# A change to a kernel

A Trainium2 kernel in Tile. Each change is traced through the code before it is run; then its result is given, and at the end why.

## The inputs

From the reference program:

~~~python
D_MODEL = 1024
BATCH = 1
SEQ = 256
DEPTH = 2
N_A = DEPTH // 2
N_B = DEPTH - N_A
HEAD_DIM = 64
CHUNK = 128
N_SG = 12
SG_WIDTH = N_SG * HEAD_DIM
DIL_PAIRS = ((128, 1), (512, 4), (2048, 16))
HEADS_PER_DIL = 4
N_DIL_HEADS = HEADS_PER_DIL * len(DIL_PAIRS)
DIL_Q_WIDTH = N_DIL_HEADS * HEAD_DIM
DIL_OUT_WIDTH = HEADS_PER_DIL * HEAD_DIM
N_MEM = 256
MEM_HEADS = 4
MEM_WIDTH = MEM_HEADS * HEAD_DIM
N_EXPERTS = 16
N_EXPERT_GROUPS = 4
EXPERTS_PER_GROUP = N_EXPERTS // N_EXPERT_GROUPS
TOP_K = 2
D_EXPERT = 1024
MOE_BLOCK = 128
ALPHA = (2 * DEPTH) ** 0.25
BETA = (8 * DEPTH) ** -0.25
LN_EPS = 1e-5
ATT_SCALE = 1.0 / math.sqrt(HEAD_DIM)
RET_HEADS = 8
RET_DK = 64
RET_DV = 128
RET_CHUNK = 128
RET_THETA = 10000.0
DSA_HEADS = 8
DSA_DIM = 64
ROT_DIM = DSA_DIM // 4
ROPE_THETA = 500000.0
IDX_HEADS = 4
IDX_DIM = 64
TOPK_MAX = 256
Q_BLOCK = 128
RWKV_HEADS = 8
RWKV_DIM = 64
DECAY_LORA = 64
AAA_LORA = 64
GATE_LORA = 128
RWKV_GN_EPS = 64e-5
D_FF = 2816
RMS_EPS = 1e-6
def setup_inputs(seed=0):
    out = dict(first_inputs(seed))
    for name, value in second_inputs(seed + 1).items():
        if name != "x":
            out[name + "_2"] = value
    return out
def setup_inputs(seed=0):
    import zlib
    import numpy as np
    out = dict(_drawn_inputs(seed))
    spreads = {}
    factors = {'sg_ln_g': 7.659,
     'sg_ln_b': 3.231,
     'norm_ffa_2': 2.7,
     'rwkv_w2_2': 8.0,
     'rwkv_a0_2': 2.848,
     'rwkv_k_k_2': 26.378,
     'rwkv_k_a_2': 5.21,
     'rwkv_ln_w_2': 16.819,
     'rwkv_ln_b_2': 23.986,
     'norm_ffb_2': 4.198,
     'norm_final_2': 22.842}
    for name, (base, spread) in spreads.items():
        noise = np.random.default_rng([zlib.crc32(name.encode()), seed]).standard_normal(out[name].shape)
        drawn = base * np.exp(spread * noise) if base else spread * noise
        out[name] = __import__('jax').numpy.asarray(drawn.astype(out[name].dtype))
    for name, factor in factors.items():
        out[name] = (out[name] * factor).astype(out[name].dtype)
    return out
~~~

## The kernel

This version passes the check below. Parts that the changes do not touch are left out, as marked.

~~~python
import math
from contextlib import ExitStack
import numpy as np
import concourse.bacc as bacc
import concourse.bass as bass
import concourse.tile as tile
from concourse import mybir
from concourse.bass_utils import run_bass_kernel_spmd
F32 = mybir.dt.float32
F32R = mybir.dt.float32r
BF = mybir.dt.bfloat16
I32 = mybir.dt.int32
# ... lines 13 to 42 left out
    same = (p[:, None, None] // 32 == c4[None, :, None])
# ... lines 44 to 66 left out
    o = 0
    for k, v in parts.items():
        off[k] = (o, v.shape[1])
        o += v.shape[1]
    table = np.ascontiguousarray(np.concatenate([v for v in parts.values()], 1).astype(f))
    lg = np.log(f(1.0) - f(2.0) ** (f(-5.0) - np.arange(8, dtype=f))).astype(f)
    rel = (np.arange(256)[None, :] - p[:, None]).astype(f)
    dec = np.where(rel[:, None, :] >= 0, np.exp(lg[None, :, None] * np.maximum(rel, 0)[:, None, :]), 0.0)
    dec = (dec * 0.125).astype(f).reshape(128, 2048)
    return table, off, np.ascontiguousarray(np.concatenate([dec, einit], 1))
class Env:
    pass
def mm3(nc, out, L, R, first, last, skip=False):
    (lh, ll), (rh, rl) = L, R
    seq = ((lh, rh), (lh, rl), (ll, rh))
    for i, (a, b) in enumerate(seq):
        m = nc.tensor.matmul(out, a, b, start=first and i == 0, stop=last and i == 2, skip_group_check=skip)
    return m
def bc(ap, axis, n):
    shape = list(ap.shape)
    idx = [slice(None)] * axis + [None] + [slice(None)] * (len(shape) - axis)
    shape.insert(axis, n)
    return ap[tuple(idx)].to_broadcast(shape)
def setup(ctx, tc, I, off):
    e = Env()
    e.tc, e.nc, e.I, e.off = tc, tc.nc, I, off
    nc = tc.nc
    P = lambda n, b, **k: ctx.enter_context(tc.tile_pool(name=n, bufs=b, **k))
    e.pool = P
    e.k = P("consts", 1)
    ident = e.k.tile([128, 128], F32, name="ident")
    nc.gpsimd.dma_start(ident, I["cst"][:, :128])
    e.c = {"ident": ident}
    e.ones = e.k.tile([128, 128], F32, name="ones")
    nc.vector.memset(e.ones, 1.0)
    e.eps = P("edge", 1, side="right").tile([128, 56], F32, name="eps")[:, :4]
    for i, v in enumerate((1e-6, 64e-5, 1e-5, -0.5 * E05)):
        nc.vector.memset(e.eps[:, i:i + 1], v)
    e.ahead, e.chain = 20000, 8000
    e.tail, e.first = (), None
    return e
def setup2(ctx, e):
    P = lambda n, b: ctx.enter_context(e.tc.tile_pool(name=n, bufs=b, reuse_waits="tile"))
    e.per = P("per", 1)
    e.w2 = [P("mw", 3), P("mwhl", 3), P("mwlo", 2)]
    ncol = e.I["cst"].shape[1] - 128
    e.cst = e.per.tile([128, ncol], F32, name="cst")
    e.c.update({k: e.cst[:, o - 128:o - 128 + w] for k, (o, w) in e.off.items() if k != "ident"})
    e.vec = e.per.tile([128, L2, NVEC], F32, name="vec")
    with e.tc.high_priority(offset=2 * e.ahead):
        e.nc.scalar.dma_start(e.vec, e.I["vecs"])
    e.half = e.per.tile([128, L2, 16], F32, name="half")
    e.less = e.per.tile([128, L2, 18], F32, name="less")
    e.gf = e.per.tile([128, D], F32, name="gf")
def constants2(e):
    e.nc.sync.dma_start(e.cst, e.I["cst"][:, 128:])
    e.nc.sync.dma_start(e.gf, bcast_row(e.I["norm_final_2"], D))
    with behind(e, e.begun):
        o = VOFF["w0"]
        e.nc.vector.tensor_scalar(e.half, e.vec[:, :, o:o + 16], 0.5, None, op0=OP.mult)
        m, k = VOFF["mu"], VOFF["k_a"] - VOFF["w0"]
        for q, x in ((e.less[:, :, 0:14], e.vec[:, :, m:m + 14]), (e.less[:, :, 14:18], e.half[:, :, k:k + 4])):
            e.nc.vector.tensor_scalar(q, x, -1.0, 1.0, op0=OP.mult, op1=OP.add)
def open_x(e, stack=None):
    e.xs = stack or ExitStack()
    p = e.xs.enter_context(e.tc.tile_pool(name="x2", bufs=1, side="right", reuse_waits="tile"))
    e.xT = p.tile([128, KD, T], F32, name="xT")
def scopes(e, kind):
    e.stack = ExitStack()
    P = lambda n, b: e.stack.enter_context(e.tc.tile_pool(name=n, bufs=b, reuse_waits="tile"))
    if kind == "ffn":
        banks(e, bank=4, sbank=2, ubank=2)
        e.rings = [e.w2, [P("fw", 3), P("fwhl", 2), P("fwlo", 3)]]
        e.act = P("fact", 2)
        e.s1 = P("fs1", 6)
        e.s2 = P("fs2", 4)
        e.s4 = P("fs4", 2)
    elif kind == "mix":
        banks(e, bank=3, abank=3, sbank=2)
        e.rings = [e.w2]
# ... lines 147 to 153 stand in the diff
    e.b4 = lambda: e.pb4.tile([128, 1024], F32, name="b4", tag="b4")
    e.y4 = lambda: e.pb4.tile([128, 4, T], F32R, name="y4", tag="b4")
    e.u1 = lambda: e.pu1.tile([128, 256], F32, name="u1")
    e.u2 = lambda: e.pu2.tile([128, 512], F32, name="u2")
    e.t4 = lambda: e.s4.tile([128, 1024], F32, name="t4")
def banks(e, **n):
    for nm, k in n.items():
        p = e.stack.enter_context(e.tc.tile_pool(name="ps" + nm, bufs=k, space=PSUM, reuse_waits="tile"))
        setattr(e, nm, lambda p=p, nm=nm: p.tile([128, 512], F32, name=nm))
def vcol(e, l, name, i):
    o = VOFF[name] + i
    return e.vec[:, l, o:o + 1]
def hcol(e, l, name, i):
    o = VOFF[name] - VOFF["w0"] + i
    return e.half[:, l, o:o + 1]
def ccol(e, l, name, i):
    o = {"mu": 0, "k_a": 14}[name] + i
    return e.less[:, l, o:o + 1]
def chunk(e, src, after=(), moving=False):
    nc = e.nc
    a = src.shape[1]
    out = []
    with e.tc.high_priority(offset=e.ahead):
        for i in range(2):
            pw, ph, pl = e.rings[i % len(e.rings)]
            w = pw.tile([128, 1024], F32, name="w")
            d = nc.sync.dma_start(w.rearrange("p (a b) -> p a b", a=a // 2), src[:, i * (a // 2):(i + 1) * (a // 2)])
            hi, lo = [turned(q, 1024, n, 32 if moving else 0) for q, n in ((ph, "whi"), (pl, "wlo"))]
            c = nc.scalar.copy(hi, w)
            with behind(e, after):
                m = nc.vector.tensor_sub(lo, w, hi.bitcast(F32))
            e.tail = (d, c, m)
            h3, l3 = [q.rearrange("p (a b) -> p a b", a=a // 2) for q in (hi, lo)]
            out += [(h3[:, k], l3[:, k]) for k in range(a // 2)]
    return out
def behind(e, tail):
    st = ExitStack()
    for i in tail:
        st.enter_context(e.tc.issue_after(i.ins))
    return st
def cols(e, wv, c0, n=256, moving=False):
    return chunk(e, wv[:, :, c0:c0 + n], (), moving)
def col(q, k):
    return q[k] if isinstance(q, list) else q[:, k]
def proj_T(e, u, h, c0=0, bank=None):
    pb = (bank or e.sbank)().rearrange("p (j t) -> p j t", j=2)
    n = len(u)
    for k in range(n):
        for j in range(2):
            mm3(e.nc, pb[:, j], [q[:, c0 + j * 128:c0 + (j + 1) * 128] for q in u[k]], [col(q, k) for q in h],
                k == 0 and j == 0, k == n - 1, skip=True)
    return pb
def proj_N(e, u, h):
    pb = e.sbank().rearrange("p (t f) -> p t f", t=2)
    n = len(u)
    for k in range(n):
        for t in range(2):
            mm3(e.nc, pb[:, t], [col(q, k)[:, t * 128:(t + 1) * 128] for q in h], u[k],
                k == 0 and t == 0, k == n - 1, skip=True)
    return pb
def rms_row(e, cols=False, bank=None):
    nc = e.nc
    s1 = e.t1()
    part = [e.t1(), e.t1()]
    for i in range(2):
        sq = e.t4()
        nc.scalar.activation(sq.rearrange("p (k t) -> p k t", k=4), e.xT[:, 4 * i:4 * i + 4], AF.Square)
        nc.vector.tensor_reduce(part[i], sq.rearrange("p (k t) -> p t k", k=4), axis=AX.X, op=OP.add)
    nc.vector.tensor_add(s1, part[0], part[1])
    pb = (bank or e.bank)()
    nc.tensor.matmul(pb[:, :T], e.ones, s1, start=True, stop=True)
    rs = e.t1()
    nc.scalar.activation(rs, pb[:, :T], AF.Sqrt, bias=e.eps[:, 0:1], scale=1.0 / D)
    nc.vector.reciprocal(rs, rs)
    if not cols:
        return rs
    pc = e.bank()
    for t in range(2):
        nc.tensor.transpose(pc[:, t * 128:(t + 1) * 128], rs[:, t * 128:(t + 1) * 128], e.c["ident"])
    rc = e.act.tile([128, 2], F32, name="rc2")
# ... lines 234 to 261 left out
def ffn(e, l, name, wi, wo):
# ... lines 263 to 266 left out
    acc = [e.bank() for _ in range(4)]
# ... lines 268 to 323 left out
def ret_stream(e, l, h, rc, g):
    nc, I = e.nc, e.I
# ... lines 326 to 332 left out
    Y = e.b4().rearrange("p (t f) -> p t f", t=2)
# ... lines 334 to 339 left out
def retention(e, l, g, src, yh, yl):
    nc, I = e.nc, e.I
    ident = e.c["ident"]
    qk, V, Y = src
    Y = Y.rearrange("p t (h v) -> p t h v", h=4)
# ... lines 345 to 348 left out
    kp = [e.u2().rearrange("p (a t) -> p a t", a=2) for _ in range(2)]
# ... lines 350 to 393 left out
    for c in range(2):
        for j in range(2):
            cur = (c, j, scores(c, j))
            if prev:
                values(*prev)
            prev = cur
# ... lines 400 to 410 left out
def dsa_stream(e, l, h, rc):
    nc, I = e.nc, e.I
    wv = I["w_in_2"][l].rearrange("(k p) f -> p k f", p=128)
    nat = [e.b4() for _ in range(2)]
# ... lines 415 to 426 left out
def dsa(e, l, src, yh, yl):
    nc, I = e.nc, e.I
# ... lines 429 to 431 left out
    qT = [e.u2().rearrange("p (a t) -> p a t", a=2) for _ in range(2)]
# ... lines 433 to 467 left out
    def select(t):
# ... lines 469 to 486 left out
        for _ in range(8):
# ... lines 488 to 507 left out
    def attend(t, a, lg):
# ... lines 509 to 519 left out
        for j in range(2):
            for kt in range(t + 1):
                nc.tensor.matmul(po[j * 64:(j + 1) * 64, a], V[:, kt], pT[:, kt, j], start=kt == 0, stop=kt == t,
                                 tile_position=(0, 64 * j))
# ... lines 524 to 529 left out
    for t in range(2):
        for a in range(4):
            cur = (t, a, probs(t, a))
            if prev:
                attend(*prev)
            prev = cur
# ... lines 536 to 540 left out
def rwkv_stream(e, l, h, rs, begun):
    nc, I = e.nc, e.I
    big = [e.t4().rearrange("p (a t) -> p a t", a=4) for _ in range(3)]
    lo = e.t2().rearrange("p (a t) -> p a t", a=2)
    sub = {}
    for n, c in enumerate(RW):
# ... lines 547 to 558 left out
def rwkv_front(e, l, sub):
    nc, I = e.nc, e.I
    ident = e.c["ident"]
    wz = e.t4()
# ... lines 563 to 572 left out
    Gs = [e.gs.tile([128, 512], F32, name="gs").rearrange("p (t k f) -> p t k f", t=2, k=2) for _ in range(4)]
# ... lines 574 to 577 left out
    for P in range(4):
# ... lines 579 to 610 left out
        nc.vector.scalar_tensor_tensor(kk, k, vcol(e, l, "k_k", P), pn[:, :256], op0=OP.mult, op1=OP.mult)
        kh = e.t1()
        nc.vector.tensor_scalar(kh, a, 1.0, hcol(e, l, "k_a", P), op0=OP.subtract, op1=OP.mult)
        nc.vector.scalar_tensor_tensor(kh, kh, 1.0, k, op0=OP.add, op1=OP.mult)
        rkp = e.t1()
        nc.vector.scalar_tensor_tensor(rkp, r, vcol(e, l, "r_k", P), kh, op0=OP.mult, op1=OP.mult)
        nc.tensor.matmul(pn[:, 256:], e.c["bones"], rkp, start=True, stop=True)
        bv = e.k1()
        nc.vector.tensor_mul(bv, pn[:, 256:], v)
        RT = e.k1()
        nc.vector.tensor_mul(c8(RT), c8(r), W[:, :, 1:33])
        bt, kt, bh, kh2 = a, kh, e.t1(), rkp
        nc.vector.scalar_tensor_tensor(bt, a, 1.0, kk, op0=OP.add, op1=OP.mult)
        nc.vector.scalar_tensor_tensor(c8(bt), c8(bt), 0.5, Wi, op0=OP.mult, op1=OP.mult)
        AT = kk
        nc.vector.scalar_tensor_tensor(c8(AT), c8(kk), -1.0, W[:, :, 0:32], op0=OP.mult, op1=OP.mult)
        nc.vector.tensor_mul(c8(kt), c8(kh), Wi)
        wc = W[:, :, 32:33].to_broadcast([128, 8, 32])
        nc.vector.tensor_mul(c8(bh), c8(bt), wc)
        nc.vector.tensor_mul(c8(kh2), c8(kt), wc)
        return RT, bv, WC, (AT, bt, kt, bh, kh2)
    def within(P, RT, bv, WC, ops):
        AT, bt, kt, bh, kh2 = ops
        ar = e.t4().rearrange("p (c h a t) -> p c h a t", c=8, h=2, a=2)
        nc.gpsimd.memset(ar, 0.0)
        for hh in range(2):
            ps = slice(hh * 64, (hh + 1) * 64)
            nc.scalar.copy(ar[ps, :, hh, 0], c8(AT)[ps])
            nc.scalar.copy(ar[ps, :, hh, 1], c8(RT)[ps])
        nat = []
        for t in range(2):
            ts = slice(t * 128, (t + 1) * 128)
            pn = e.bank().rearrange("p (a d) -> p a d", a=4)
            for i, q in enumerate((AT, bh, kh2, sub[8 + P])):
                nc.tensor.transpose(pn[:, i], q[:, ts], ident)
            n1, n2 = e.k1(), e.k1()
            nc.scalar.copy(n1, pn[:, 0:2].rearrange("p a d -> p (a d)"))
            nc.scalar.copy(n2, pn[:, 2:4].rearrange("p a d -> p (a d)"))
            nat.append((n1[:, 0:128], n1[:, 128:256], n2[:, 0:128], n2[:, 128:256]))
        pg = e.bank().rearrange("p (t k f) -> p t k f", t=2, k=2)
        for t in range(2):
            for kb, src in enumerate((kt, bt)):
                for c in range(4):
                    ch = 4 * t + c
                    nc.tensor.matmul(pg[32 * c:32 * c + 32, t, kb], src[:, ch * 32:(ch + 1) * 32],
                                     ar[:, ch].rearrange("p h a t -> p (h a t)"), start=True, stop=True,
                                     tile_position=(0, 32 * c))
        nc.scalar.copy(Gs[P], pg)
        for t in range(2):
            for c in range(4):
                dst = lt[c].rearrange("g s t -> s g t")[:, P * 4 + 2 * t:P * 4 + 2 * t + 2, :]
                nc.sync.dma_start(dst, Gs[P][32 * c:32 * c + 32, t, 1].rearrange("p (h a t) -> p h a t", h=2, a=2)[:, :, 0])
        keep[P] = (nat, RT, bv, WC)
    q = [None] * 4
    for P in range(5):
        if P < 4:
            q[P] = scaled(P)
        if P:
            within(P - 1, *q[P - 1])
    return Gs, keep, sgl
def rwkv_back(e, l, front):
    nc, I = e.nc, e.I
    ident = e.c["ident"]
    Gs, keep, sgl = front
    lt, xt = I["lscr"], I["xscr"]
    LX = e.t4()
    ltf = lt.rearrange("c g s t -> (c g) (s t)")
    for hf in range(2):
        nc.sync.dma_start(LX[hf * 64:(hf + 1) * 64], ltf)
    nc.vector.memset(LX[:, 0:1024:33], 1.0)
    LXv = LX.rearrange("p (s t) -> p s t", s=32)
    X = e.t2().rearrange("p (s t) -> p s t", s=16)
    nc.sync.dma_start(X, I["dec"][:, 2048:].rearrange("p (s t) -> p s t", s=16))
    for t in range(1, 32):
        tmp = e.t2().rearrange("p (s t) -> p s t", s=16)[:, :, :t + 1]
        nc.vector.tensor_mul(tmp, X[:, :, :t + 1], bc(LXv[:, :t + 1, t], 1, 16))
        nc.vector.tensor_reduce(X[:, :, t], tmp, axis=AX.X, op=OP.add)
    xtf = xt.rearrange("c g (f s) t -> f (c g) (s t)", f=2)
    for hf in range(2):
        nc.sync.dma_start(xtf[hf], X[hf * 64:(hf + 1) * 64].rearrange("p s t -> p (s t)"))
# ... lines 691 to 699 stand in the diff
    f = lambda q: q.rearrange("p c t -> p (c t)")
    cm = bc(e.c["cmask"], 2, 64)
    heads = [slice(0, 64), slice(64, 128)]
    MT, NA, RpT, Y = [[None, None] for _ in range(4)]
    def masks(t, P):
        an, bn, kn, vn = keep[P][0][t]
        W1 = h2(e.t1())
        nc.gpsimd.tensor_copy(W1[:, 0, 64:128], an[:, 0:64])
        nc.gpsimd.tensor_copy(W1[:, 1, 0:64], an[:, 64:128])
        EK = e.t1().rearrange("p (h c t) -> p h c t", h=2, c=4)
        g = Gs[P][:, t].rearrange("p k (h a t) -> p k h a t", h=2, a=2)
        nc.vector.tensor_mul(EK, bc(g[:, 0, :, 0], 2, 4), bc(m4("m_str"), 1, 2))
        ER = e.t2().rearrange("p (q c t) -> p q c t", q=4, c=4)
        g4 = Gs[P][:, t].rearrange("p k (h a t) -> p (k h) a t", h=2, a=2)
        nc.vector.tensor_mul(ER, bc(g4[:, :, 1], 2, 4), bc(m4("m_inc"), 1, 4))
        bm, vm = [e.t2().rearrange("p (h c d) -> p h c d", h=2, c=4) for _ in range(2)]
        for o, q in ((bm, h2(bn)), (vm, h2(vn))):
            for j in range(2):
                nc.gpsimd.tensor_tensor(o[:, j], bc(q[:, j], 1, 4), cm, op=OP.mult)
        p1 = h2(e.bank()[:, :128])
        for j in range(2):
            nc.tensor.matmul(p1[:, j], f(EK[:, j]), vn[:, heads[j]], start=True, stop=True)
        nc.scalar.copy(W1.rearrange("p h (i d) -> p (h i) d", i=2)[:, 0:4:3], p1)
        return W1, ER, bm, vm
    def solve(t, P, W1):
        EX = e.t1().rearrange("p (h c t) -> p h c t", h=2, c=4)
        nc.vector.tensor_mul(EX, bc(XC[:, 4 * P + 2 * t:4 * P + 2 * t + 2], 2, 4), bc(m4("m_blk"), 1, 2))
        p2 = h2(e.bank()[:, :256])
        for j in range(2):
            nc.tensor.matmul(p2[:, j], f(EX[:, j]), W1[:, j], start=True, stop=True)
        GQ = e.t1()
        nc.scalar.copy(GQ, p2.rearrange("p h d -> p (h d)"))
        return GQ
    def chunks(t, P, ER, bm, vm, GQ):
        if P == 0:
            MT[t] = e.t4().rearrange("p (a c k) -> p a c k", a=4, c=4)
            NA[t] = e.t4().rearrange("p (c a v) -> p c a v", c=4, a=4)
            RpT[t] = e.t2().rearrange("p (a t) -> p a t", a=4)
            Y[t] = e.t2().rearrange("p (a v) -> p a v", a=4)
        nat, RT, bv, WC = keep[P]
        an, bn, kn, vn = nat[t]
        G = (GQ[:, 64:128], GQ[:, 128:192])
        Q = (GQ[:, 0:64], GQ[:, 192:256])
        qm = e.t2().rearrange("p (h c d) -> p h c d", h=2, c=4)
        nc.vector.tensor_mul(qm, bc(GQ.rearrange("p (h d) -> p h d", h=4)[:, 0:4:3], 2, 4), bc(cm, 1, 2))
        bm, vm, qm = [q.rearrange("p h c d -> p h (c d)") for q in (bm, vm, qm)]
        bk = e.bank()
        pr, py = bk[:, 128:256], bk[:, :128]
        for j, js in enumerate(heads):
            nc.tensor.matmul(py[:, js], f(ER[:, 2 + j]), Q[j], start=True, stop=False)
            nc.tensor.matmul(py[:, js], f(ER[:, j]), vn[:, js], start=False, stop=True)
        for j, js in enumerate(heads):
            nc.tensor.matmul(pr[js], G[j], f(ER[:, 2 + j]), start=True, stop=True, tile_position=(0, 64 * j))
        nc.vector.tensor_add(RpT[t][:, P], pr, RT[:, t * 128:(t + 1) * 128])
        nc.scalar.copy(Y[t][:, P], py)
        bk = e.bank()
        pm, pN = bk[:, :256], bk[:, 256:]
        for j, js in enumerate(heads):
            nc.tensor.matmul(pm[js], G[j], bm[:, j], start=True, stop=True, tile_position=(0, 64 * j))
        for j, js in enumerate(heads):
            nc.tensor.matmul(pN[js], bn[:, js], qm[:, j], start=True, stop=False, tile_position=(0, 64 * j))
            nc.tensor.matmul(pN[js], kn[:, js], vm[:, j], start=False, stop=True, tile_position=(0, 64 * j))
        dd = e.t1().rearrange("p (c k) -> p c k", c=4)
        nc.vector.tensor_mul(dd, bc(e.c["id64"], 1, 4), bc(WC[:, 4 * t:4 * t + 4], 2, 64))
        nc.vector.tensor_add(MT[t][:, P], pm.rearrange("p (c k) -> p c k", c=4), dd)
        nc.scalar.copy(NA[t][:, :, P], pN.rearrange("p (c v) -> p c v", c=4))
    q = {}
    def stage(t, P):
        if P < 4:
            q[t, P] = masks(t, P)
        if P:
            W1, ER, bm, vm = q[t, P - 1]
# ... lines 772 to 793 stand in the diff
        nc.vector.tensor_reduce(st[:, 0], y8, axis=AX.X, op=OP.add)
        nc.vector.tensor_scalar(st[:, 0], st[:, 0], 1.0 / 64, None, op0=OP.mult)
        nc.vector.tensor_sub(y8, y8, bc(st[:, 0], 2, 64))
        sq = e.t2().rearrange("p (h d) -> p h d", h=8)
        nc.scalar.activation(sq, y8, AF.Square)
        nc.vector.tensor_reduce(st[:, 1], sq, axis=AX.X, op=OP.add)
        nc.scalar.activation(st[:, 1], st[:, 1], AF.Sqrt, bias=e.eps[:, 1:2], scale=1.0 / 64)
        nc.vector.reciprocal(st[:, 1], st[:, 1])
        nc.vector.tensor_mul(y8, y8, bc(st[:, 1], 2, 64))
        pt = e.bank().rearrange("p (a t) -> p a t", a=4)
        for P in range(4):
            nc.tensor.transpose(pt[:, P], Y[t][:, P], ident)
            nc.scalar.activation(yT[P][:, t * 128:(t + 1) * 128], pt[:, P], AF.Identity, bias=vcol(e, l, "ln_b", P),
                                 scale=vcol(e, l, "ln_w", P))
    for P in range(5):
        stage(0, P)
    stage(1, 0)
    for c in range(4):
# ... lines 812 to 818 stand in the diff
def rwkv_out(e, l, front, yT, yh, yl):
    nc, I = e.nc, e.I
    _, keep, sgl = front
    g2 = e.t2()
    nc.scalar.dma_start(g2, I["rwkv_g2_2"][l])
    for P in range(4):
        bv = keep[P][2]
        nc.vector.tensor_add(yT[P], yT[P], bv)
        pg = e.bank()
        nc.tensor.matmul(pg[:, :256], g2[:, P * 128:(P + 1) * 128], sgl, start=True, stop=True)
        nc.vector.tensor_mul(yT[P], pg[:, :256], yT[P])
        split_act(e, yT[P], yh[:, P], yl[:, P])
def mixer(e, l):
    nc, I = e.nc, e.I
    scopes(e, "mix")
    h = gain_h(e, l, "norm_mix")
    begun = [rwkv_product(e, l, h, n) for n in range(2)]
    with behind(e, e.tail[1:]):
        rs, rc = rms_row(e, cols=True)
    wv = I["w_in_2"][l].rearrange("(k p) f -> p k f", p=128)
    pr = I["p_ret_2"][l].rearrange("(k p) f -> p k f", p=128)
    pd = I["p_dsa_2"][l].rearrange("(k p) f -> p k f", p=128)
    pw = I["p_rwkv_2"][l].rearrange("(k p) f -> p k f", p=128)
    wo = I["w_out_2"][l].rearrange("(k p) f -> p k f", p=128)
    v = lambda q: q.rearrange("p (j t) -> p j t", j=2)
    rs2 = bc(rs, 1, 2)
    def gates(b):
        gb = [e.b4() for _ in range(2)]
        gt = [gb[c // 2][:, 512 * (c % 2):512 * (c % 2) + 512] for c in range(4)]
        for c in range(4):
            pb = proj_T(e, cols(e, wv, GATE0 + b * 1024 + c * 256), h)
            nc.vector.tensor_mul(v(gt[c]), pb, rs2)
            nc.scalar.activation(gt[c], gt[c], AF.Tanh, scale=0.5)
        return gt
    def branch(gt, w, y, n, m):
        for c in range(4):
            if c * 256 % n == 0:
                u = cols(e, w, c * 256, n)
            pb = proj_T(e, u, y, c * 256 % n)
            nc.vector.scalar_tensor_tensor(v(gt[c]), v(gt[c]), 1.0, pb, op0=OP.add, op1=OP.mult)
            if m is not None:
                nc.vector.tensor_add(m[c], m[c], gt[c])
        return m or gt
    xsp = I["xspill"].rearrange("p (k t) -> p k t", k=KD)
    nc.gpsimd.dma_start(xsp, e.xT)
    e.xs.close()
    us = ExitStack()
    e.stack.enter_context(e.tc.tile_pool(name="b4pad", bufs=1)).tile([128, 32], F32, name="b4pad")
    for st, nm, name, n in ((e.stack, "pb4", "b4", 11), (e.stack, "pk", "keep", 24), (e.stack, "gs", "gs", 4),
                            (us, "pu1", "pu1", 2), (us, "pu2", "pu2", 10)):
        setattr(e, nm, st.enter_context(e.tc.tile_pool(name=name, bufs=n, reuse_waits="tile")))
    rw = rwkv_stream(e, l, h, rs, begun)
    gd = gates(1)
    ds = dsa_stream(e, l, h, rc)
    gr = gates(0)
    rt = [ret_stream(e, l, h, rc, g) for g in range(2)]
    with e.tc.high_priority(offset=e.chain):
        front = rwkv_front(e, l, rw)
        yd = [e.y4() for i in range(2)]
        dsa(e, l, ds, *yd)
        yT = rwkv_back(e, l, front)
        yr = [[None, None], [None, None]]
        for g in range(2):
            yr[0][g], yr[1][g] = e.y4(), e.y4()
            retention(e, l, g, rt[g], yr[0][g], yr[1][g])
    yr8 = [[q[k // 4][:, k % 4] for k in range(8)] for q in yr]
    us.close()
    open_x(e)
    nc.gpsimd.dma_start(e.xT, xsp)
    m = branch(gd, pd, yd, 512, None)
    m = branch(gr, pr, yr8, 256, m)
    gw = gates(2)
    yw = [e.y4() for i in range(2)]
    with e.tc.high_priority(offset=e.ahead):
        rwkv_out(e, l, front, yT, *yw)
    m = branch(gw, pw, yw, 512, m)
    mg = [[e.y4(), e.y4()] for _ in range(2)]
    mg8 = [[q[k // 4][:, k % 4] for k in range(8)] for q in mg]
    for c in range(4):
        hi, lo = [q[c // 2][:, 2 * (c % 2):2 * (c % 2) + 2] for q in mg]
# ... lines 899 to 928 left out
    P = lambda n, b: ctx.enter_context(e.tc.tile_pool(name=n, bufs=b, reuse_waits="tile"))
# ... lines 930 to 948 left out
    nc, I = e.nc, e.I
# ... lines 950 to 969 left out
    P = lambda n, b: e.stack.enter_context(e.tc.tile_pool(name=n, bufs=b, reuse_waits="tile"))
    if kind == "att":
        banks(e, bank=2, obank=4, sbank=2)
        e.whl = P("whl1", 4)
        e.wlo = P("wlo1", 4)
        e.act = P("act1", 2)
        e.s2 = P("as2", 2)
# ... lines 977 to 981 left out
    e.t2 = lambda: e.s2.tile([128, 512], F32, name="t2")
def bcast_row(ap, n):
    return bass.AP(tensor=ap.tensor, offset=ap.offset, ap=[[0, 128], [1, n]])
def rows(pool, queue, srcs, n):
    out = []
    for i, s in enumerate(srcs):
# ... lines 988 to 1006 left out
    with e.tc.high_priority(offset=e.ahead):
# ... lines 1008 to 1013 left out
    with e.tc.high_priority(offset=e.ahead):
# ... lines 1015 to 1022 left out
def transposes(e, xs, bank, evac):
    pt = [bank().rearrange("p (a t) -> p a t", a=2) for _ in range(4)]
# ... lines 1025 to 1062 left out
    nc, I = e.nc, e.I
# ... lines 1064 to 1085 left out
def keep_clock(e, after, n):
    pb = e.fbank()
    with e.tc.issue_after(after.ins):
        for _ in range(n):
# ... lines 1090 to 1093 left out
def mem_attention(e, qmT, oh, ol):
# ... lines 1095 to 1111 left out
    def attend(pr, t, p):
# ... lines 1113 to 1122 left out
        for m in range(2):
            for j in range(2):
                js = slice(64 * j, 64 * j + 64)
                hd = 2 * pr + j
                nc.tensor.matmul(po[js], mv[:, m, hd * 64:(hd + 1) * 64], pT[pr][:, j, m], start=m == 0, stop=m == 1,
                                 tile_position=(0, 64 * j))
        split_act(e, po, oh[:, pr], ol[:, pr])
    prev = None
    for pr in range(2):
        for t in range(2):
            cur = (pr, t, probs(pr, t))
            if prev:
                attend(*prev)
            prev = cur
    attend(*prev)
def out_proj(e, w, parts):
# ... lines 1139 to 1141 left out
    for i, (k0, a) in enumerate(parts):
# ... lines 1143 to 1148 left out
        with e.tc.high_priority(offset=e.ahead):
# ... lines 1150 to 1154 left out
        for z, (j, t, n) in enumerate(order):
# ... lines 1156 to 1165 left out
def attn_a(e):
    nc, I = e.nc, e.I
# ... lines 1168 to 1190 left out
    with e.tc.high_priority(offset=e.ahead):
# ... lines 1192 to 1215 left out
    with e.tc.high_priority(offset=e.chain):
# ... lines 1217 to 1225 left out
        for pr in range(6):
            pb = e.bank()[:, :T].rearrange("p (t f) -> p t f", t=2)
            for t in range(2):
                for j in range(2):
                    gi = 2 * pr + j
                    nc.tensor.matmul(pb[64 * j:64 * j + 64, t], gv[t][:, gi * 64:(gi + 1) * 64], sw[:, gi],
                                     start=True, stop=True, tile_position=(0, 64 * j))
# ... lines 1233 to 1243 left out
def attn_b(e):
    nc, I = e.nc, e.I
# ... lines 1246 to 1271 left out
    with e.tc.high_priority(offset=e.ahead):
# ... lines 1273 to 1287 left out
    def scores(c, t):
        nk = 128 * (t + 1)
        S = act.tile([128, 4, 256], F32, name="S")[:, :, :nk]
        hs = slice(4 * c, 4 * c + 4)
        for a in range(2):
            ps = e.obank()[:, :2 * nk].rearrange("p (h k) -> p h k", h=2)
            nc.tensor.matmul(ps, q[c][:, a, t * 128:(t + 1) * 128], k[c][:, a, :, :nk], start=True, stop=True)
            for j in range(2):
                nc.vector.scalar_tensor_tensor(S[:, 2 * a + j], rel[:, c, 256 - nk:], float(SLOPES[4 * c + 2 * a + j]),
                                               ps[:, j], op0=OP.mult, op1=OP.add)
        nc.vector.tensor_reduce(nm[:, t, hs], S, axis=AX.X, op=OP.max, negate=True)
        for j in range(4):
            hd = 4 * c + j
            nc.scalar.activation(S[:, j], S[:, j], AF.Exp, bias=nm[:, t, hd:hd + 1], accum_out=l[:, t, hd:hd + 1])
        return S
    def turn(c, t, S):
        for kt in range(t + 1):
            pp = e.bank().rearrange("p (h q) -> p h q", h=4)
            for j in range(4):
                nc.tensor.transpose(pp[:, j], S[:, j, kt * 128:(kt + 1) * 128], ident)
# ... lines 1308 to 1342 left out
    with e.tc.high_priority(offset=e.chain):
# ... lines 1344 to 1359 left out
    with e.tc.high_priority(offset=e.chain):
        for c in range(1, 3):
            for t in range(2):
                cur = (c, t, scores(c, t))
# ... lines 1364 to 1366 left out
                prev = cur
# ... lines 1368 to 1387 left out
def route(e, l, xT, norm):
# ... lines 1389 to 1397 left out
    for k in range(KD):
        g = 32 * (k % 4)
        nc.tensor.matmul(pq[g:g + 32], wg[:, k], xT[:, k], start=k < 4, stop=k >= 4,
                         skip_group_check=True, tile_position=(0, g))
# ... lines 1402 to 1407 left out
    for t, (mu, rs, nm) in enumerate(norm):
        nc.vector.scalar_tensor_tensor(sh[:, t], e.wsb[l][:, :16], nm, e.wsb[l][:, 16:], op0=OP.mult, op1=OP.add)
    nc.vector.tensor_reduce(pl, pt.rearrange("p t (g f) -> p t f g", g=4)[:, :, :16], axis=AX.X, op=OP.add)
    for t, (mu, rs, nm) in enumerate(norm):
# ... lines 1412 to 1420 left out
    s4 = sel.rearrange("p t (g i j) -> p t g i j", g=4, i=2)
    nc.vector.tensor_tensor(hi, sel[:, :, 0::2], sel[:, :, 1::2], op=OP.max)
    nc.vector.tensor_add(cc[:, :, :, 0], s4[:, :, :, 0, 0], s4[:, :, :, 0, 1])
    nc.vector.tensor_add(cc[:, :, :, 1], s4[:, :, :, 1, 0], s4[:, :, :, 1, 1])
# ... lines 1425 to 1464 left out
def moe(e, l, done, kv):
    nc, I, tc = e.nc, e.I, e.tc
# ... lines 1467 to 1469 left out
    P = lambda nm: st.enter_context(tc.tile_pool(name=nm, bufs=1, reuse_waits="tile"))
# ... lines 1471 to 1481 left out
    tiles = [(w, x, u) for pr in range(8) for w in ("w_gate", "w_up", "w_down") for u in range(4)
             for x in (2 * pr, 2 * pr + 1)]
    loaded, turn, slots = {}, [0], e.ring + 3
# ... lines 1485 to 1512 left out
    with behind(e, (taken,)):
        for t, x in enumerate(e.xn):
# ... lines 1515 to 1523 left out
    for after, n in zip((done, *steps), CLOCK):
# ... lines 1525 to 1559 left out
    def residual():
        for n in range(2):
            sl = slice(n * 512, (n + 1) * 512)
            gb = [e.fbank() for _ in range(2)]
# ... lines 1564 to 1586 left out
    def product(lhs):
        pb = [e.bank(), e.bank()]
        for u in range(4):
            ws = []
            for _ in range(2):
# ... lines 1592 to 1600 left out
            for j, k, n, sl in parts:
                for i in range(2):
                    m = nc.tensor.matmul(pb[n][64 * i:64 * i + 64], lhs(k, i), ws[i][j][:, sl],
                                         start=k == 0, stop=k == KD - 1, tile_position=(0, 64 * i))
# ... lines 1605 to 1611 left out
    for pr in range(8):
# ... lines 1613 to 1651 left out
        py = product(lambda k, i: aT[:, k, 64 * i:64 * i + 64])
# ... lines 1653 to 1657 left out
        for n in range(2):
            sl = slice(n * 512, (n + 1) * 512)
            last = pr == 7 and n
            copied = nc.scalar.copy(y[:, sl], py[n])
# ... lines 1662 to 1676 left out
    for t, n in enumerate(norm):
# ... lines 1678 to 1687 left out
def moe_overflow(e, l, gate, pos, mi, parts, a, yacc):
    nc, I, tc = e.nc, e.I, e.tc
    cnt = nc.values_load(mi[0:1, 0:1], min_val=0, max_val=T)
    with tc.If(cnt > CAP):
        with ExitStack() as st:
            P = lambda n, b: st.enter_context(tc.tile_pool(name=n, bufs=b))
            w1, o1 = P("ovw", 1), P("ov", 1)
            for r in range(1, T // CAP):
                with tc.For_i(0, 16) as ex:
# ... lines 1697 to 1740 left out
                    py = prod(I["w_down"], lambda k: aT[:, k])
                    for n in range(2):
                        nc.scalar.copy(a[:, n * 512:(n + 1) * 512], py[n][:CAP])
# ... lines 1744 to 1754 left out
def final_norm(e, out):
    nc = e.nc
    warm(e, AF.Sqrt, e.done)
    pt = [[b() for g in range(2)] for b in (e.sbank, e.ubank)]
    yo = [e.act.tile([128, D], F32, name="yo", bufs=2) for _ in range(2)]
    z = [e.act.tile([128, 512], F32, name="z", bufs=2) for _ in range(2)]
    ss = e.act.tile([128, 2, 2], F32, name="fss")
    for g in range(2):
        for t in range(2):
            with e.tc.high_priority(offset=e.ahead):
                for a in range(4):
                    nc.tensor.transpose(pt[t][g][:, a * 128:(a + 1) * 128], e.xT[:, 4 * g + a, t * 128:(t + 1) * 128],
                                        e.c["ident"])
            nc.scalar.activation(e.t2(), pt[t][g], AF.Square, accum_out=ss[:, t, g:g + 1])
            if g == 0:
                nc.vector.tensor_mul(z[t], pt[t][0], e.gf[:, :512])
    rs = e.act.tile([128, 2], F32, name="frs")
    nc.vector.tensor_reduce(rs, ss, axis=AX.X, op=OP.add)
    nc.scalar.activation(rs, rs, AF.Sqrt, bias=e.eps[:, 0:1], scale=1.0 / D)
    nc.vector.reciprocal(rs, rs)
    for t in range(2):
        r = rs[:, t:t + 1]
        nc.scalar.activation(yo[t][:, :512], z[t], AF.Copy, scale=r)
        nc.vector.scalar_tensor_tensor(yo[t][:, 512:], pt[t][1], r, e.gf[:, 512:], op0=OP.mult, op1=OP.mult)
        for g in range(2):
            (nc.scalar, nc.sync)[g].dma_start(out[0][t * 128:(t + 1) * 128, g * 512:(g + 1) * 512],
                                              yo[t][:, g * 512:(g + 1) * 512])
    e.stack.close()
def emit(tc, I, out, off):
    with ExitStack() as ctx:
        e = setup(ctx, tc, I, off)
        e.overflow = True
        nc = tc.nc
        with ExitStack() as c1:
            setup1(c1, e)
            moe(e, 0, attn_a(e), True)
            moe(e, 1, attn_b(e), False)
            open_x(e, e.late)
            e.stack = ExitStack()
            banks(e, fbank=2, bank=4)
            to_transposed(e)
            e.stack.close()
        setup2(ctx, e)
        for l in range(L2):
            ffn(e, l, "norm_ffa", I["ffa_w_in_2"][l], I["ffa_w_out_2"][l])
            if l == 0:
                constants2(e)
            mixer(e, l)
            ffn(e, l, "norm_ffb", I["ffb_w_in_2"][l], I["ffb_w_out_2"][l])
        final_norm(e, out)
        e.xs.close()
def host_vecs(inp):
    out = []
    for l in range(L2):
        cols = []
        for n, w in VEC:
            key = (n if n.startswith("norm") else "rwkv_" + n) + "_2"
            cols.append(np.asarray(inp[key][l]).reshape(w, 128).T)
        out.append(np.concatenate(cols, 1))
    return np.ascontiguousarray(np.stack(out, 1))
DIRECT = ("x", "w_in_a", "w_out_a", "sg_ln_g", "sg_ln_b", "sg_b", "w_in_b", "w_out_b", "w_k_shared", "w_v_shared",
          "w_mem_k", "w_mem_v", "ln1_g", "ln1_b", "ln2_g", "ln2_b", "w_router", "b_router", "w_gate", "w_up", "w_down",
          "ffa_w_in_2", "ffa_w_out_2", "w_in_2", "rwkv_w2_2", "rwkv_a2_2", "rwkv_g2_2", "p_ret_2", "p_dsa_2",
          "p_rwkv_2", "w_out_2", "ffb_w_in_2", "ffb_w_out_2",
          "norm_final_2")
def host_arrays(inputs):
    inp = {k: np.asarray(v) for k, v in inputs.items()}
    arr = {n: np.ascontiguousarray(inp[n]) for n in DIRECT}
    table, off, dec = constant_tables()
    dtab, rtab = block1_tables()
    arr.update(cst=table, dec=dec, dtab=dtab, route=rtab)
    arr["vecs"] = host_vecs(inp)
    ln = [np.stack([inp[n][l].reshape(KD, 128).T for n in ("ln1_g", "ln1_b", "ln2_g", "ln2_b")], 1) for l in range(2)]
    arr["lnv"] = np.ascontiguousarray(np.stack(ln, 1))
    pair = lambda x: x.reshape(4, 128, 2).transpose(1, 0, 2).reshape(128, KD)
    ln = [np.stack([pair(inp[n][l]) for n in ("ln1_g", "ln1_b")], 1) for l in range(2)]
    arr["lnp"] = np.ascontiguousarray(np.stack(ln, 1))
    arr["xT0"] = np.ascontiguousarray(inp["x"][0].T)
    arr["memT"] = np.ascontiguousarray(inp["mem"][0].T)
    arr["sgwT"] = np.ascontiguousarray(inp["sg_w"][0].transpose(2, 0, 1))
# ... lines 1835 to 1841 stand in the diff
        feeds[name] = a
        I[n] = nc.dram_tensor(name, a.shape, mybir.dt.from_np(a.dtype), kind="ExternalInput").ap()
    out = nc.dram_tensor("out_0_dram", (1, T, D), F32, kind="ExternalOutput").ap()
    for n in ("lscr", "xscr"):
        I[n] = nc.dram_tensor(n, (4, 16, 32, 32), F32, kind="Internal").ap()
    I["xspill"] = nc.dram_tensor("xspill", (128, KD * T), F32, kind="Internal").ap()
    with tile.TileContext(nc, schedule_with_timeline_sim=True) as tc:
        emit(tc, I, out, off)
    r = run_bass_kernel_spmd(nc, [feeds], core_ids=[0])
    return r.results[0]["out_0_dram"]
~~~

## The check

Each version is built for the chip and then run in the instruction-level simulator with its race detector on. The run must end, and the outputs must be finite and agree with the reference within bounds. A version can fail by a data race, a semaphore race, a deadlock, NaN or inf, wrong values, a read of memory that it has not written, or a refusal by the build. The simulator fills memory that was never written with NaN and refuses most reads of bytes that still belong to an earlier tile. Tile gives a tile its slot at its first write; tiles of one tag take their slots in the order in which the code first writes them, while other ready work may be reordered; a deadlock over slots is found when the kernel is built. The race detector takes semaphore waits and drains, with what follows from them, as order. Queue order serves between TensorE's matmuls and transposes, except in the row-tile case below; on another engine it does not order a compute instruction's write after an earlier compute instruction's read, whatever the distance. It also counts as data races, when nothing orders them, two engines on one PSUM bank and 32-partition quadrant, reads included; two matmuls from different row tiles of one tiling mode into one bank and quadrant; and two Pool instructions in which different Q7 cores both read or both write the same 16 partitions, the cores being counted from each operand's start partition. A wait on an engine's compute instruction covers its earlier compute instructions. Most reads of SBUF or PSUM bytes last written under another tensor's name are refused, padding included.

## Change 1, to the kernel above

~~~diff
--- before.py
+++ after.py
@@ -147,7 +147,7 @@
         e.act = P("act", 2)
         e.s1 = P("s1", 12)
         e.s2 = P("s2", 8)
-        e.s4 = P("s4", 5)
+        e.s4 = P("s4", 7)
     e.t1 = lambda n=256: e.s1.tile([128, 264], F32, name="t1")[:, :n]
     e.k1 = lambda: e.pk.tile([128, 256], F32, name="k1")
     e.t2 = lambda n=512: e.s2.tile([128, 514], F32, name="t2")[:, :n]
@@ -691,9 +691,11 @@
     XC = e.t2().rearrange("p (g t) -> p g t", g=16)
     for c in range(4):
         nc.sync.dma_start(XC[32 * c:32 * c + 32], xt[c].rearrange("g s t -> s g t"))
-    S2 = e.t4()
-    nc.gpsimd.memset(S2, 0.0)
-    S = [S2[:, i * 512:(i + 1) * 512].rearrange("p (a v) -> p a v", a=4) for i in range(2)]
+    S = []
+    for _ in range(3):
+        S2 = e.t4()
+        nc.gpsimd.memset(S2, 0.0)
+        S += [S2[:, i * 512:(i + 1) * 512].rearrange("p (a v) -> p a v", a=4) for i in range(2)]
     m4 = lambda n: e.c[n].rearrange("p (c t) -> p c t", c=4)
     yT = [e.t1() for _ in range(4)]
     h2 = lambda q: q.rearrange("p (h d) -> p h d", h=2)
@@ -772,22 +774,23 @@
             chunks(t, P - 1, ER, bm, vm, solve(t, P - 1, W1))
     py = [None, None]
     def step(t, c):
-        if c == 0:
-            py[t] = e.bank().rearrange("p (a v) -> p a v", a=4)
         ch = 4 * t + c
-        cur, nxt = S[ch % 2], S[(ch + 1) % 2]
+        cur, nxt = S[ch % 6], S[(ch + 1) % 6]
+        pS = e.bank()[:, :256].rearrange("p (a v) -> p a v", a=4)
         for P in range(4):
-            nc.tensor.matmul(py[t][32 * c:32 * c + 32, P], RpT[t][:, P, 32 * c:32 * c + 32], cur[:, P],
-                             start=True, stop=True, tile_position=(0, 32 * c))
-        if ch < 7:
-            pS = e.bank()[:, :256].rearrange("p (a v) -> p a v", a=4)
-            for P in range(4):
-                for j, js in enumerate(heads):
-                    nc.tensor.matmul(pS[js, P], MT[t][:, P, c], cur[:, P, js], start=True, stop=True,
-                                     tile_position=(0, 64 * j))
-            for js in heads:
-                nc.vector.tensor_add(nxt[js, :, js], pS[js], NA[t][js, c])
+            for j, js in enumerate(heads):
+                nc.tensor.matmul(pS[js, P], MT[t][:, P, c], cur[:, P, js], start=True, stop=True,
+                                 tile_position=(0, 64 * j))
+        for js in heads:
+            nc.vector.tensor_add(nxt[js, :, js], pS[js], NA[t][js, c])
+    def outputs(t):
+        py[t] = e.bank().rearrange("p (a v) -> p a v", a=4)
+        for P in range(4):
+            for c in range(4):
+                nc.tensor.matmul(py[t][32 * c:32 * c + 32, P], RpT[t][:, P, 32 * c:32 * c + 32], S[(4 * t + c) % 6][:, P],
+                                 start=True, stop=True, tile_position=(0, 32 * c))
     def norm(t):
+        outputs(t)
         nc.vector.tensor_add(Y[t], Y[t], py[t])
         y8 = Y[t].rearrange("p a (h d) -> p (a h) d", h=2)
         st = e.act.tile([128, 3, 8], F32, name="gst")
@@ -812,7 +815,7 @@
         step(0, c)
         stage(1, c + 1)
     norm(0)
-    for c in range(4):
+    for c in range(3):
         step(1, c)
     norm(1)
     return yT
@@ -1835,7 +1838,7 @@
     return arr, off
 def kernel(**inputs):
     arr, off = host_arrays(inputs)
-    nc = bacc.Bacc("TRN2", target_bir_lowering=False, num_devices=1, dynamic_dma_scratch_size=8192)
+    nc = bacc.Bacc("TRN2", target_bir_lowering=False, num_devices=1, dynamic_dma_scratch_size=1024)
     feeds, I = {}, {}
     for n, a in arr.items():
         name = f"in_{n}_dram"
~~~

### Trace

1. The hunks in the diff's order:
 - `scopes`, kind "mix": pool `s4` (tag t4, [128,1024] F32, 4096 B per partition) goes from 5 to 7 slots.
 - State setup: one `S2` tile becomes three, each zeroed on Pool, so `S` has 6 views of 512 columns.
 - `step`: the `py` matmuls leave it, the guard `if ch < 7` goes, and indices are taken mod 6.
 - `outputs(t)` is new: one `bank` tile, 16 matmuls from `RpT[t]` and `S`, called first in `norm(t)`.
 - The second loop runs `range(3)`.
 - `dynamic_dma_scratch_size` goes from 8192 to 1024.

2. Are the state indices right? `cur, nxt = S[ch % 6], S[(ch + 1) % 6]`. Trips ch=0..3 read S[0..3] and write S[1..4]. `norm(0)` then runs `outputs(0)`, reading `S[(4 * t + c) % 6]` = S[0],S[1],S[2],S[3], which are states 0 to 3. Then ch=4 reads S[4] and writes S[5]; ch=5 reads S[5] and writes S[0]; ch=6 reads S[0] and writes S[1]. `outputs(1)` reads S[4],S[5],S[0],S[1], states 4 to 7. State 7 comes from ch=6, as before. The old ch=7 made only outputs, so `range(3)` loses nothing.

3. Is S[0] overwritten too early? State 6 goes into S[0] at ch=5, coded after `outputs(0)` reads it, and S[1] at ch=6 likewise. The VectorE writes follow TensorE reads of the same tile in trace order, so Tile records the write-after-read and adds the semaphore. Closed.

4. Who writes the off-diagonal parts? `nc.vector.tensor_add(nxt[js, :, js], ...)` writes partitions 0-63 with columns 0-63 and partitions 64-127 with columns 64-127. The matmuls of `outputs` read `S[(4 * t + c) % 6][:, P]` whole. Zeros elsewhere come from `nc.gpsimd.memset(S2, 0.0)` over all 1024 columns of each of the three tiles. On reuse of S[0] and S[1] the same diagonal blocks are replaced and the zeros stay. Each memset starts at partition 0 on 128 partitions, so every Q7 core keeps its own 16 partitions. No NaN enters here.

5. Does `outputs` break a PSUM rule? Its contraction is 128 rows at `tile_position=(0, 32 * c)`: row tile 0 only, column tiles 0/32/64/96 into matching partitions. The Trainium skill's page "PSUM — Partial Sum Buffer" says that different column tiles may write one bank on disjoint partitions, while row tiles may not. There is only one row tile. Each matmul is a single start/stop group; `start` at P=1 clears bits in its quadrant, not data, and nothing accumulates there. The bank's 512 columns on all partitions are written before `tensor_add(Y[t], Y[t], py[t])` reads them. Operands are F32 in SBUF, as legal as the old ones.

6. `pS`: partitions `js` take column tiles 0 and 64, and all 4 values of P with both halves are written before either add. At ch=6 `MT[1][:, P, 2]` and `NA[1][js, 2]` exist from `chunks(1, P)` for P=0..3. Sound.

7. t4 slots: `LX` ends with the solve loop. After it come three `S2`, MT[0], NA[0], MT[1], NA[1] = 7, against the pool's 7. Formerly one + 4 = 5 of 5. Even if all seven live to `norm(1)`, no eighth t4 is written in the printed part of `rwkv_back`. The larger ring is exactly matched.

8. t2 slots (8): can the later read of `RpT[0]` deadlock? It was last read in `step(0,3)`, before `stage(1,4)`; now it lives past that stage. XC, RpT[0], Y[0], RpT[1], Y[1] hold 5, leaving 3 for ER, bm, vm, qm. By first writes: with vm(1,1), ER(1,2), bm(1,2) in them, vm(1,2) needs a slot. ER(1,2) is released by the `py`/`pr` matmuls of chunks(1,2), which need GQ and no t2 slot. vm(1,2) takes it; `pm` of chunks(1,2) releases bm(1,2), qm(1,1) takes that, and `pN` of (1,1) frees vm(1,1) and qm(1,1).

9. Next round: ER(1,3), bm(1,3); ER leaves by its matmuls, vm(1,3) enters, bm leaves, qm(1,2) enters, `pN` of (1,2) frees two, and qm(1,3) enters. So `stage(1,4)` ends with RpT[0] still held. This depends on ready work running ahead, which the slot rule permits. Whether the omitted `sgl` holds a t2 is not shown.

10. Bank slots (3) for that route: formerly `py[0]` held one throughout the steps. Now at most `bk` with pm/pN of one trip, the next trip's `bk`, and a transient are needed. `outputs(0)` takes its bank after `stage(1,4)`, is drained by one VectorE add, and then `pt` follows. Pressure falls.

11. Does the space fit? s4 grows by 2 × 4096 = 8192 B and scratch falls by 7168, so the net is +1024 B in the mixer scope. Printed pools there: mw rings 34048, s1 12672, s2 16640, s4 28672, b4 45056, keep 24576, gs 8192, pu1 2048, pu2 20480, b4pad 128 = 192512, plus consts, edge and gf 5344 = 197856. The limit is a little under 229376 - 1024, about 228,200. `cst`, `vec`, `act` and the `h` tiles depend on omitted widths, so the total cannot be formed; about 30 KiB remain for them. No printed line shows an overflow.

12. Is a 1024 B scratch enough for DMAs on the Pool queue? Printed users: `ident` (128 short rows) and `xspill` out and back (128 contiguous rows of 8192 B). The skill's "DMA: Bandwidth & Descriptors" page counts 9 descriptors of 16 B per side and engine for a 128-partition transfer, or 144 B. If the rings divide evenly, 1024 B on 16 partitions is 1024 B per engine per side, room for 64. The printed transfers fit on that reckoning. Any Pool DMA in the omitted MoE lines is not shown, and the Trainium skill does not give a smallest legal scratch.

13. Weighing: values, PSUM, zeroing and t4 counts close. The riskiest new access is the late read of `RpT[0]` and S[0..3] in `outputs(0)`; it closes by the release order of steps 8 and 9 and by `norm(0)` standing before `step(1, c)`. What remains is the net 1024 B and the small scratch, either of which the build could refuse. The forecast is a pass, with that refusal as the main doubt.

Verdict before the run: it passes the check (chance of passing: 75 in 100).

### Result

The version passed the check. It also gave the right result on a Trainium2 chip.

## Why change 1 passed

A near version deadlocked:

~~~text
DeadlockException: Deadlock detected!
Tile t4_12919 (needed by I-12943, InstTensorCopy from kernel.py::767) is waiting for a slot of tag 't4' (without tag= or offset=, a tile's tag is its name) of pool 's4' (bufs=6); all of that tag's slots are held by t4_12668, t4_12670, t4_12672, t4_12719, t4_12720, t4_12918.
Tile bank_13058 (needed by I-13059, InstMatmult from kernel.py::782) is waiting for a slot of tag 'bank' (without tag= or offset=, a tile's tag is its name) of pool 'psbank' (bufs=3); all of that tag's slots are held by bank_12933, bank_12990, bank_13047.
[cut]
~~~

From that version to this one:

~~~diff
--- before.py
+++ after.py
@@ -148,5 +148,5 @@
         e.s1 = P("s1", 12)
         e.s2 = P("s2", 8)
-        e.s4 = P("s4", 6)
+        e.s4 = P("s4", 7)
     e.t1 = lambda n=256: e.s1.tile([128, 264], F32, name="t1")[:, :n]
     e.k1 = lambda: e.pk.tile([128, 256], F32, name="k1")
@@ -1839,5 +1839,5 @@
 def kernel(**inputs):
     arr, off = host_arrays(inputs)
-    nc = bacc.Bacc("TRN2", target_bir_lowering=False, num_devices=1, dynamic_dma_scratch_size=8192)
+    nc = bacc.Bacc("TRN2", target_bir_lowering=False, num_devices=1, dynamic_dma_scratch_size=1024)
     feeds, I = {}, {}
     for n, a in arr.items():
~~~

The tightest place is tag `t4` of pool `s4`. After `LX`, `rwkv_back` writes three `S2` tiles, then `MT[0]`, `NA[0]`, `MT[1]` and `NA[1]`: seven tiles, and `P("s4", 7)` gives each its own slot.

The near version had `P("s4", 6)`. Its message lists six holders and `t4_12919` waiting. By count and order these are likely the three `S2`, `MT[0]`, `NA[0]` and `MT[1]`, with `NA[1]` waiting at `nc.scalar.copy(NA[t][:, :, P], ...)`.

That copy drains the bank holding `pN`, so the bank stays held. `MT[0]` and `NA[0]` are freed only after the remaining `step(0, c)` trips. Each trip needs a bank for `pS`, and all three are held: `bank_13058` waits at a matmul, likely `nc.tensor.matmul(pS[js, P], ...)`. The `S2` tiles live until the later steps and `outputs`. The waits close a cycle.

The seventh slot lets `NA[1]` be written and the bank drain. The deciding rule, a slot at first write and first writes of one tag in code order, is the check's and the message shows it.

The slot costs 4096 B. The scratch cut from 8192 to 1024 likely pays for it; seven slots with 8192 is not run. The old code needed only one `S2` plus four, five of five.

The trace in hindsight. The forecast was right. Step 7 decided it: three `S2` and four `MT`/`NA` tiles against seven slots, and the near version shows that six fail. Step 7 did not trace the cycle that one slot fewer would close through the banks.



The pass settles that the build accepts the sizes of step 11, whose total rested on left-out widths, and the small scratch of step 12, where Pool DMAs in left-out lines were open. The run and the chip result support the state indices of step 2. The release route of steps 8 and 9 was reasoned, not observed; the pass shows only that the `t2` and `bank` waits resolve.

To carry over. When a state buffer grows from one tile to several in a shared tag, count every tile of that tag alive together against `bufs`, and check whether a tile left waiting is the one whose write drains a PSUM bank that the releasing step needs.
